# A change to a kernel

A Trainium2 kernel in raw Bass. Each change is traced through the code before it is run; then its result is given, and at the end why.

## The inputs

From the reference program:

~~~python
D_MODEL = 1024
BATCH = 1
SEQ = 512
DEPTH = 2
D_CONV = D_MODEL
CONV_WIDTH = 3
RET_HEADS = 4
RET_QK_DIM = 128
RET_V_DIM = 256
RET_QK = RET_HEADS * RET_QK_DIM
RET_V = RET_HEADS * RET_V_DIM
CHUNK = 128
ROPE_BASE = 10000.0
D_FF = 4 * D_MODEL
EPS = 1e-6
MAX_START = 1024
IN_SIZES = (D_CONV, D_CONV, D_CONV, RET_QK, RET_QK, RET_V, RET_V, D_MODEL, D_MODEL)
D_IN = 3 * D_CONV + 2 * RET_QK + 2 * RET_V + 2 * D_MODEL
DEPTH_2 = 1
GRID_W = 64
CTX_LEN = 256
N_MIXERS = 2
N_MOD = 6
NORM_EPS = 1e-6
NA_HEADS = 16
NA_HEAD_DIM = D_MODEL // NA_HEADS
NA_WIN_H = 8
NA_WIN_W = 16
HY_FILTER_WIDTH = 64
HY_EMB_DIM = 33
HY_BANDS = (HY_EMB_DIM - 1) // 2
HY_SHORT_WIDTH = 3
HY_DECAY_TARGET = 1e-2
HY_SHORT_DECAY_PCT = 0.3
HY_LONG_DECAY_PCT = 1.5
D_FF_2 = 2816
FFN_CONV_WIDTH = 3
_drawn_inputs = setup_inputs
def setup_inputs(seed=0):
    out = dict(first_inputs(seed))
    for name, value in second_inputs(seed + 1).items():
        if name != "x":
            out[name + "_2"] = value
    return out
def setup_inputs(seed=0):
    import zlib
    import numpy as np
    out = dict(_drawn_inputs(seed))
    spreads = {}
    factors = {'ret_norm': 6.576,
     'norm_final': 2.727,
     'l0_norm1_2': 7.842,
     'l0_na_q_gain_2': 8.0,
     'l0_na_k_gain_2': 8.0,
     'l0_na_rpb_2': 8.0,
     'l0_ffn_conv_b_2': 31.567,
     'l0_norm2_2': 8.0}
    for name, (base, spread) in spreads.items():
        noise = np.random.default_rng([zlib.crc32(name.encode()), seed]).standard_normal(out[name].shape)
        drawn = base * np.exp(spread * noise) if base else spread * noise
        out[name] = __import__('jax').numpy.asarray(drawn.astype(out[name].dtype))
    for name, factor in factors.items():
        out[name] = (out[name] * factor).astype(out[name].dtype)
    return out
~~~

## The kernel

This version passes the check below. Parts that the changes do not touch are left out, as marked.

~~~python
from contextlib import ExitStack
import numpy as np
import concourse.bass as bass
from concourse import mybir
F32 = mybir.dt.float32
F32R = mybir.dt.float32r
I32 = mybir.dt.int32
ACT = mybir.ActivationFunctionType
ALU = mybir.AluOpType
AX_X = mybir.AxisListType.X
P = 128
D = 1024
DT = D // P
S = 512
DEPTH = 2
EPS = 1e-6
RING = 4
BLK = DT * P
LOW_COLS = 2 * P
RH, RQK, RV = 4, 128, 256
TOK = S // P
ROPE_BASE = 10000.0
FF = 4 * D
FF_GROUPS = FF // D
# ... lines 25 to 42 left out
LAYER_JOBS = JOB_FF + FF_GROUPS * FF_GROUP_JOBS
# ... lines 44 to 51 left out
LAYER_TILES = TILE_FF + FF_GROUPS * DT
# ... lines 53 to 56 left out
MOD_TILES = 6 * DT
MOD_LAYER = MOD_TILES // DEPTH
MOD_GROUP = MOD_LAYER // FF_GROUPS
MOD_CTX = 2 * DT // FF_GROUPS
MOD_REST = MOD_GROUP - MOD_CTX
MOD_ORDER = [t for g in range(FF_GROUPS) for t in
             [g * MOD_CTX + s for s in range(MOD_CTX)] + [2 * DT + g * MOD_REST + s for s in range(MOD_REST)]]
MOD_ORDER += range(2 * DT + FF_GROUPS * MOD_REST, MOD_TILES)
CTX = 256
GRID_W, GRID_H = 64, S // 64
NH, HD = 16, 64
WIN = 16
CT = CTX // P
TILES = NH // 2
STEPS = TOK
KEYS = 256
# ... lines 73 to 75 left out
REAL_KEYS = [s.stop - s.start for s in REAL]
MASKS = sum(REAL_KEYS)
MASK_OFF = [0, REAL_KEYS[0], REAL_KEYS[0] + REAL_KEYS[1]]
UNIT_KEYS = KEYS + CTX
HEAD_KEYS = S + CTX
# ... lines 81 to 85 left out
V_STARTS = [0, 64, 192, 320, 384]
# ... lines 87 to 95 left out
ATT_JOB = DEPTH * LAYER_JOBS
ATT_ROUND = ATT_JOB // RING
ATT_JOBS = 3 * TILES
WO_JOB = ATT_JOB + ATT_JOBS
# ... lines 100 to 102 left out
ATT_TILE = DEPTH * LAYER_TILES
ATT_EV = DEPTH * EV_LAYER
# ... lines 105 to 110 left out
PAR_FINAL = DEPTH * PAR_LAYER
# ... lines 112 to 117 left out
PAR_BMOD = PAR_CB2 + FF2_T
PAR_BCTX = PAR_BMOD + 2 * MOD_TILES
PAR_FREQ = PAR_BCTX + 4 * DT
PAR_COND = PAR_FREQ + 1
PARAMS = -(-(PAR_COND + 2 * DT) // 8) * 8
HALF_PI = float(np.pi / 2)
PI_LOW = 3.1415925
INV_2PI = float(1.0 / (2.0 * np.pi))
TWO_PI_1 = 6.28125
TWO_PI_2 = 1.9350051879882812e-03
TWO_PI_3 = float(2 * np.pi - 6.28125 - 1.9350051879882812e-03)
ROUND_MAGIC = 12582912.0
# ... lines 130 to 136 stand in the diff
        KB = 1024
        base = -(-nc.sbuf_base // 64) * 64
        def at(name, offset, shape, dt=F32):
            return nc.alloc_sbuf_tensor_at(name, [P, *shape], dt, offset=base + offset)
        def pair(name, offset):
            return (at(name + "_hi", offset, [DT, S], F32R), at(name + "_lo", offset + 16 * KB, [DT, S], F32R),
                    at(name + "_hi_f", offset, [DT, S]), at(name + "_lo_f", offset + 16 * KB, [DT, S]))
        X = at("X", 0, [DT, S])
        H_hi, H_lo, Hf, Hlf = pair("H", 16 * KB)
        A_hi, A_lo, Af, Alf = pair("A", 48 * KB)
        B_hi, B_lo, Bf, Blf = pair("B", 80 * KB)
        C_hi, C_lo, Cf, Clf = pair("C", 112 * KB)
# ... lines 149 to 153 left out
        par = at("par", 204 * KB, [PARAMS])
        ones = at("ones", 204 * KB + 4 * PARAMS, [P])
        mod = at("mod", 204 * KB + 4 * PARAMS + 512, [2 * MOD_TILES])
# ... lines 157 to 159 left out
        mod_ctx = at("mod_ctx", 204 * KB + 4 * PARAMS + 512 + 8 * MOD_TILES + 320, [4 * DT])
        rstd = at("rstd", 207 * KB, [S])
        rstd_sq = at("rstd_sq", 209 * KB, [S])
        token_rstd = at("token_rstd", 211 * KB, [2 * TOK])
# ... lines 164 to 170 left out
        ctx_acc = at("ctx_acc", 106 * KB, [MOD_CTX, P])
        mod_w = at("mod_w", 80 * KB, [MOD_GROUP, BLK])
        ST = at("ST", 112 * KB, [3, 2, S], F32R)
        st_tmp = at("st_tmp", 124 * KB, [2, S])
        V_hi = at("V_hi", 80 * KB, [TOK, RH * RV], F32R)
        V_lo = at("V_lo", 96 * KB, [TOK, RH * RV], F32R)
# ... lines 177 to 183 left out
        weigh_roots = at("weigh_roots", 211 * KB + 128, [DT])
        eps_sq = at("eps_sq", 211 * KB + 192, [1])
        SUM1, SQUARES1 = 2, (0, 1)
        q_hi = at("q_hi", 96 * KB, [2, S], F32R)
        q_lo = at("q_lo", 100 * KB, [2, S], F32R)
        q_lo_f = at("q_lo_f", 100 * KB, [2, S])
        k_hi = at("k_hi", 104 * KB, [2 * HEAD_KEYS + S - CTX], F32R)
        k_lo = at("k_lo", 110 * KB, [2 * HEAD_KEYS + S - CTX], F32R)
        k_lo_f = at("k_lo_f", 110 * KB, [2 * HEAD_KEYS + S - CTX])
        v_sb = at("v_sb", 116 * KB, [2, 7, P])
        prob = at("prob", 123 * KB, [2, S])
        pt = at("pt", 127 * KB, [2, 4, 2, P])
# ... lines 196 to 202 stand in the diff
        vt = at("vt", 94 * KB, [S])
        bias = at("bias", 192 * KB, [BIAS_SLOTS * BIAS_LEN + CTX])
        vt_ctx = at("vt_ctx", 203 * KB, [CTX])
        ctx_sq = at("ctx_sq", 72 * KB, [DT, CTX])
        ctx_sum = at("ctx_sum", 218 * KB, [CTX])
        ctx_root = at("ctx_root", 219 * KB, [CTX])
        gated = at("gated", 112 * KB, [2, S + 2])
        conv = at("conv", 120 * KB, [2, S])
        gains = at("gains", 204 * KB + 4 * PARAMS + 512 + 8 * MOD_TILES + 128, [3 * DT + 8])
        stat = at("stat", 204 * KB + 4 * PARAMS + 512 + 8 * MOD_TILES + 256, [12])
        MIN, SUM, INV, IDLE = 0, 2, 4, 6
# ... lines 214 to 219 stand in the diff
        w_hi_ready = sem("w_hi_ready")
        w_lo_ready = sem("w_lo_ready")
        jobs_done = sem("jobs_done")
        bank_free = sem("bank_free")
        tiles_ready = sem("tiles_ready")
        ev_ready = sem("ev_ready")
        ss_ready = sem("ss_ready")
        ms_ready = sem("ms_ready")
        rt_ready = sem("rt_ready")
        h_scaled = sem("h_scaled")
        h_high = sem("h_high")
        sc_ready = sem("sc_ready")
# ... lines 232 to 239 left out
        mod_read = sem("mod_read")
# ... lines 241 to 243 left out
        u_ready = sem("u_ready")
        ss1_ready = sem("ss1_ready")
        last_squared = sem("last_squared")
        ms1_ready = sem("ms1_ready")
        rt1_ready = sem("rt1_ready")
        ctx_loaded = sem("ctx_loaded")
        ctx_squared = sem("ctx_squared")
        par_loaded = sem("par_loaded")
        decay_loaded = sem("decay_loaded")
        angles_ready = sem("angles_ready")
        sines_ready = sem("sines_ready")
        cond_sig = sem("cond_sig")
# ... lines 256 to 261 stand in the diff
        ctx_ms_ready = sem("ctx_ms_ready")
        ctx_rt_ready = sem("ctx_rt_ready")
        hc_scaled = sem("hc_scaled")
        hc_high = sem("hc_high")
        hc_ready = sem("hc_ready")
        ctx_mm = sem("ctx_mm")
        sq_ready = {kind: sem(f"sq_{kind}_ready") for kind in ("kc", "k", "q")}
        raw_copied = {kind: sem(f"raw_{kind}_copied") for kind in ("kc", "k", "q")}
        sum_ready = {kind: sem(f"sum_{kind}_ready") for kind in ("kc", "k", "q")}
        root_ready = {kind: sem(f"root_{kind}_ready") for kind in ("kc", "k", "q")}
        item_ready = {kind: sem(f"item_{kind}_ready") for kind in ("kc", "k", "q")}
        vt_ready = sem("vt_ready")
        v_mm = sem("v_mm")
# ... lines 275 to 287 left out
        out_stored = sem("out_stored")
        by_group = mod[:, :].rearrange("p (g s w) -> p g s w", s=MOD_GROUP, w=2)
        def vector(which, m=0, who=0):
            if who:
                return mod_ctx[:, (which * DT + m) * 2:(which * DT + m) * 2 + 1]
            at_tile = MOD_ORDER.index(which * DT + m)
            return mod[:, at_tile * 2:at_tile * 2 + 1]
        def all_of(which, who=0):
            if who:
                return mod_ctx[:, 2 * which * DT:2 * (which + 1) * DT].rearrange(
                    "p (g s w) -> p g s w", s=MOD_CTX, w=2)[:, :, :, 0]
            if which < 2:
                g = which * DT // MOD_CTX
# ... lines 301 to 306 stand in the diff
            return ap.rearrange("p (c r) -> p c r", r=GRID_H)
        def job_of(T, kind):
            return ATT_JOB + 3 * T + ("k", "q", "v").index(kind)
        def ctx_values(T):
            return ps[:, CTX_BANK, CTX:2 * CTX] if T else ps[:, OUT_BANK, 0:CTX]
        def ctx_sums(T):
            return ps[:, CTX_BANK, CTX:2 * CTX] if T else ps[:, SUM_BANK, 0:CTX]
        def head_bias(head, kind):
            o = (head % BIAS_SLOTS) * BIAS_LEN + kind * KEYS
            own = bias[:, o:o + KEYS]
            return bass.AP(tensor=own.tensor, offset=own.offset,
                           ap=[list(own.ap[0]), [BIAS_SLOTS * BIAS_LEN - o, 2], [1, KEYS]])
        block = ctx.enter_context(nc.Block())
        @block.sync
        def _(sp):
# ... lines 322 to 325 left out
            def load_rounds(first, last):
                with sp.Fori(first, last) as i:
# ... lines 328 to 354 left out
        def _(pool):
# ... lines 356 to 363 left out
            def low_rounds(first, last):
                with pool.Fori(first, last) as i:
# ... lines 366 to 385 left out
            pool.wait_ge(late_loaded, 16 * LATE)
# ... lines 387 to 399 left out
        def _(pe):
            def product(dst, w, xs, start, stop):
                for a, (l, r) in enumerate(((0, 0), (0, 1), (1, 0))):
                    mm = nc.tensor.matmul(dst, w[l], xs[r], start=start and a == 0, stop=stop and a == 2)
                return mm
            def job(n, q, hi, lo, tiles, kt=DT):
                pe.wait_ge(w_lo_ready, n + 1)
                pe.wait_ge(bank_free, n + 1)
                for k in range(kt):
                    if tiles is not None:
                        pe.wait_ge(tiles_ready, tiles + (k + 1))
                    mm = product(ps[:, q, :], (w_hi[:, q, k * P:(k + 1) * P], w_lo[:, q, k * P:(k + 1) * P]),
                                 (hi[:, k, :], lo[:, k, :]), k == 0, k == kt - 1)
                mm.then_inc(jobs_done, 1)
            def jobs(n0, count, hi, lo, tiles, kt=DT):
                with pe.Fori(0, count // RING) as i:
                    for q in range(RING):
                        job(n0 + i * RING + q, q, hi, lo, tiles, kt)
# ... lines 418 to 423 stand in the diff
                nc.tensor.matmul(ps[:, NORM_BANK, :], ones[:, :], E[:, SUMSQ, :], start=True,
                                 stop=True).then_inc(ms_ready, 1)
            def value_jobs(L, n0, tiles):
                pe.wait_ge(bank_free, n0 + RING)
                for i in range(V_JOBS // RING):
                    if i == 1:
                        pe.wait_ge(rt_ready, 2 * L + 1)
                        if L:
                            pe.wait_ge(mod_read, L)
                    for q in range(RING):
                        if i == 0 and q == 2:
                            norm_sum(2 * L, True)
                        pe.wait_ge(w_lo_ready, n0 + i * RING + (q + 1))
                        for kk in range(V_TILES):
                            k = q * V_TILES + kk
                            pe.wait_ge(tiles_ready, tiles + (k + 1))
                            for t in range(TOK):
                                mm = product(ps[:, i * TOK + t, :],
# ... lines 442 to 444 left out
                        mm.then_inc(jobs_done, 1)
            def attention(L, n):
                def g_job(m):
                    job(n + JOB_G + m, m % RING, H_hi, H_lo, L * LAYER_TILES + TILE_H)
                def scores(u):
                    h, j = divmod(u, TOK)
# ... lines 451 to 459 left out
                def values(u):
                    h, j = divmod(u, TOK)
# ... lines 462 to 465 left out
                    for t in range(2):
                        v = slice((2 * h + t) * P, (2 * h + t + 1) * P)
                        mm = product(ps[:, O_BANKS[h % 2] + t, j * P:S], (V_hi[:, j, v], V_lo[:, j, v]),
                                     (ST[:, u % 3, 0, 0:n], ST[:, u % 3, 1, 0:n]), j == 0, j == TOK - 1)
                    mm.then_inc(pv_done, 1)
                def variance(h):
# ... lines 472 to 474 left out
                    nc.tensor.matmul(ps[:, VAR_BANK, :], ones[:, :], Alf[:, h, :], start=True, stop=False)
                    nc.tensor.matmul(ps[:, VAR_BANK, :], ones[:, :], Alf[:, RH + h, :], start=False,
                                     stop=True).then_inc(var_ready, 1)
                units = RH * TOK
# ... lines 479 to 482 left out
                for u in range(units):
# ... lines 484 to 486 left out
                    if u % TOK == 1 and u > TOK:
                        variance(u // TOK - 1)
# ... lines 489 to 497 left out
            pe.sem_inc(mod_used, 1)
            for L in range(DEPTH):
# ... lines 500 to 518 left out
                for g in range(FF_GROUPS):
                    hi, lo = ((A_hi, A_lo), (C_hi, C_lo))[g % 2]
                    ng = n + JOB_FF + g * FF_GROUP_JOBS
                    if g == 0:
                        job(ng, 0, H_hi, H_lo, tiles + TILE_H2)
                        norm_sum(2 * L + 1)
                        for m in range(1, DT):
                            job(ng + m, m % RING, H_hi, H_lo, tiles + TILE_H2)
                    elif L == DEPTH - 1 and g == FF_GROUPS - 1:
                        for m in range(DT):
                            job(ng + m, m % RING, H_hi, H_lo, tiles + TILE_H2)
                            if m == 3:
                                pe.wait_ge(ctx_ss_ready, 1)
                                nc.tensor.matmul(ps[:, NORM_BANK, 0:CTX], ones[:, :], ctx_sum[:, :], start=True,
                                                 stop=True).then_inc(ctx_ms_ready, 1)
                    else:
# ... lines 535 to 549 stand in the diff
                return w_hi[:, q, k * P:(k + 1) * P], w_lo[:, q, k * P:(k + 1) * P]
            def dense(T, kind, first, last):
                n = job_of(T, kind)
                if first == 0:
                    pe.wait_ge(w_lo_ready, n + 1)
                    if kind == "k" and T:
                        pe.wait_ge(sq_ready["q"], T)
                    if kind == "q" and T:
                        pe.wait_ge(vt_ready, 2 * T)
                    if kind == "v":
                        pe.wait_ge(sq_ready["k"], T + 1)
                for k in range(first, last):
                    if T == 0 and kind == "k":
                        pe.wait_ge(tiles_ready, ATT_TILE + (k + 1))
                    mm = product(ps[:, n % 2, :], weight_tiles(n, k), (H_hi[:, k, :], H_lo[:, k, :]),
                                 k == 0, k == DT - 1)
                if last == DT:
                    mm.then_inc(jobs_done, 1)
            def dense_ctx(T, kind):
# ... lines 569 to 579 left out
                for k in range(DT):
                    if T == 0 and kind == "k":
                        pe.wait_ge(hc_ready, k + 1)
                    mm = product(dst, weight_tiles(n, k), (HC_hi[:, k, :], HC_lo[:, k, :]), k == 0, k == DT - 1)
                mm.then_inc(ctx_mm, 1)
            def head_sums(T, kind):
                pe.wait_ge(sq_ready[kind], T + 1)
                if kind == "kc":
                    dst, src = ctx_sums(T), sq_kc
                    pe.wait_ge(vt_ready, 2 * T)
                elif kind == "k":
                    dst, src = ps[:, SUM_BANK, :], sq_k
# ... lines 592 to 594 left out
                else:
                    dst, src = ps[:, SUM_BANK, :], sq_q
                    pe.wait_ge(root_ready["k"], T + 1)
                nc.tensor.matmul(dst, block_sb[:, :], src[:, :], start=True, stop=True).then_inc(sum_ready[kind], 1)
            def turn_values(T, part):
# ... lines 600 to 604 left out
                for c, tile in enumerate(range(4) if part == 0 else range(4, 7)):
                    if tile < len(V_STARTS):
                        src = vt[:, V_STARTS[tile]:V_STARTS[tile] + P]
                    else:
                        src = vt_ctx[:, (tile - 5) * P:(tile - 4) * P]
                    mm = nc.tensor.transpose(ps[:, SUM_BANK, c * P:(c + 1) * P], src, ident_sb[:, :])
                mm.then_inc(v_mm, 1)
            def scores(g):
# ... lines 613 to 619 left out
                first = (T % 2) * HEAD_KEYS + KEY0[i]
                for a, (l, r) in enumerate(((0, 0), (0, 1), (1, 0))):
                    for head in range(2):
                        rows = slice(HD * head, HD * head + HD)
                        mm = nc.tensor.matmul(
                            ps[:, SCORE_BANKS[head], :], (q_hi, q_lo)[l][rows, T % 2, i * P:(i + 1) * P],
                            (k_hi, k_lo)[r][rows, first:first + 2 * step].rearrange("p (a n) -> p a n", n=step)[:, :, 0:KEYS],
                            start=a == 0, stop=a == 2)
                        if a == 2:
                            mm.then_inc(s_ready, 1)
            def turn(g, head):
# ... lines 631 to 633 left out
                for c, at_col in enumerate(CHUNK_COLS[g % STEPS]):
                    mm = nc.tensor.transpose(ps[:, TURN_BANK, c * P:(c + 1) * P], prob[:, head, at_col:at_col + P],
                                             ident_sb[:, :])
                mm.then_inc(turned, 1)
            def weigh(T, side):
# ... lines 639 to 645 left out
                for c, tile in enumerate((VX0, VX1, SHARED_V[side])):
# ... lines 647 to 649 left out
                for t, (tile, rows) in enumerate(OWN_V[side]):
                    for head in range(2):
                        mm = nc.tensor.matmul(ps[cols[head], OUT_BANK, o0 + t * P:o0 + (t + 1) * P],
                                              v_sb[rows, T % 2, tile, cols[head]], pt[rows, head, 3, t, :],
                                              start=False, stop=t == 1)
                mm.then_inc(weighed, 1)
            def output(m, first, last):
                if first == 0:
# ... lines 658 to 664 left out
                for k in range(first, last):
                    pe.wait_ge(o_split, k + 1)
                    mm = product(ps[:, m, :], weight_tiles(WO_JOB + m, k), (B_hi[:, k, :], A_lo[:, k, :]),
                                 k == 0, k == DT - 1)
                if last == DT:
                    mm.then_inc(jobs_done, 1)
            def split_sum(v, last, count):
                pe.wait_ge(ss_ready, v + 1)
                nc.tensor.matmul(ps[:, NORM_BANK, :], ones[:, :], E[:, SUMSQ, :], start=True, stop=False)
                pe.wait_ge(last, count)
                nc.tensor.matmul(ps[:, NORM_BANK, :], ones[:, :], E[:, 0, :], start=False,
                                 stop=True).then_inc(ms_ready, 1)
            dense_ctx(0, "k")
# ... lines 678 to 683 stand in the diff
            dense_ctx(0, "v")
            head_sums(0, "kc")
            dense_ctx(1, "k")
            for k in range(DT):
                dense(0, "k", k, k + 1)
                dense(0, "q", k, k + 1)
            head_sums(0, "k")
            dense(0, "v", 0, DT)
            head_sums(0, "q")
            dense(1, "k", 0, DT)
            turn_values(0, 0)
            dense(1, "q", 0, 2)
# ... lines 696 to 770 left out
            for k in range(DT):
                mm = product(ps[:, 0, :], (wo_hi[:, k * P:(k + 1) * P], wo_lo[:, k * P:(k + 1) * P]),
                             (B_hi[:, k, :], A_lo[:, k, :]), k == 0, k == DT - 1)
            mm.then_inc(jobs_done, 1)
            for m in range(WO_AHEAD + 1, DT):
                job(WO_JOB + m, m % RING, B_hi, A_lo, None)
            split_sum(2 * DEPTH + 1, last_squared, 1)
            n, tile = FF2_ROUND * RING, ATT_TILE + 2 * DT
            for g, kt in enumerate(FF2_GROUPS):
                hi, lo = ((A_hi, A_lo), (B_hi, B_lo))[g % 2]
                if g == 0:
                    pe.wait_ge(w_lo_ready, n + 2)
                    pe.wait_ge(bank_free, n + 2)
                    for k in range(DT):
                        pe.wait_ge(tiles_ready, ATT_TILE + DT + k + 1)
                        for q in range(2):
                            mm = product(ps[:, q, :], weight_tiles(n + q, k), (H_hi[:, k, :], H_lo[:, k, :]),
                                         k == 0, k == DT - 1)
                            if k == DT - 1:
                                mm.then_inc(jobs_done, 1)
# ... lines 791 to 799 left out
        def _(act):
            act.dma_start(par[:, :], params).then_inc(par_loaded, 16)
# ... lines 802 to 822 left out
            def gate(r, s, src, dst):
                act.wait_ge(bank_free, r * RING + (s + 1 + RING))
                nc.scalar.activation(dst, src, ACT.Sigmoid).then_inc(ev_ready, 1)
# ... lines 826 to 830 left out
            def root(v, dst, by_token=False):
                act.wait_ge(ms_ready, v + 1)
                if by_token:
                    nc.scalar.activation(token_rstd[:, :], ps[:, TOKEN_BANK, 0:2 * TOK], ACT.Sqrt, bias=eps[:, :],
# ... lines 835 to 837 left out
            def stream_high(m, base, L):
                nc.scalar.activation(H_hi[:, m, :], X[:, m, :], ACT.Copy,
                                     scale=par[:, base + L * PAR_LAYER + m:base + L * PAR_LAYER + m + 1]).then_inc(h_high, 1)
# ... lines 841 to 863 left out
            def high_parts(v, shift):
                for m in range(DT):
                    act.wait_ge(h_scaled, v * DT + (m + 1))
                    nc.scalar.activation(H_hi[:, m, :], Hlf[:, m, :], ACT.Identity,
                                         bias=vector(shift, m)).then_inc(h_high, 1)
            act.wait_ge(par_loaded, 32)
            for j in range(X_PARTS):
                part = slice(j * X_PART, (j + 1) * X_PART)
                act.wait_ge(x_loaded[j], 16)
                for m in range(j * X_PART, (j + 1) * X_PART):
                    stream_high(m, PAR_NORM1, 0)
                if j < RING - 1:
                    first_high(j)
# ... lines 877 to 882 stand in the diff
                if L == 0:
                    act.wait_ge(angles_ready, 1)
                    nc.scalar.activation(rope[:, 0, :], Cf[:, 4, :], ACT.Sin).then_inc(sines_ready, 1)
                    nc.scalar.activation(rope[:, 1, :], Cf[:, 5, :], ACT.Sin).then_inc(sines_ready, 1)
                phase(r + JOB_V // RING + 1, (V_JOBS + QK_JOBS) // RING - 1)
                for m in range(EARLY_G):
                    ahead(r + JOB_G // RING, m)
                    gate(r + JOB_G // RING, m, early[:, m, :], early[:, EARLY_G + m, :])
                for h in range(RH):
                    act.wait_ge(pv_done, L * (RH * TOK) + TOK * (h + 1))
                    for t in range(2):
                        nc.scalar.activation(Clf[:, 2 * h + t, :], ps[:, O_BANKS[h % 2] + t, :], ACT.Copy)
                        sq = nc.scalar.activation(Alf[:, h + RH * t, :], ps[:, O_BANKS[h % 2] + t, :], ACT.Square)
# ... lines 896 to 908 left out
                for g in range(FF_GROUPS):
                    rg = r + (JOB_FF + g * FF_GROUP_JOBS) // RING
                    act.wait_ge(mod_used, L * FF_GROUPS + g + 1)
                    act.dma_start(mod_w[:, :, :], mod_weights[L * FF_GROUPS + g]).then_inc(mod_loaded, 16)
# ... lines 913 to 915 left out
                    elif L == DEPTH - 1 and g == FF_GROUPS - 1:
# ... lines 917 to 933 left out
                    if g < FF_GROUPS - 1:
                        phase(rg + DT // RING, DT // RING)
                    else:
                        for m in range(DT):
                            ahead(rg + (DT + m) // RING, m % RING)
                            if L < DEPTH - 1:
                                stream_parts(rg * RING + DT, m, PAR_NORM1, L + 1)
                            else:
                                if m < 6:
                                    ctx_high(2 + m)
                                final_parts(rg * RING + DT, m)
            act.wait_ge(jobs_done, ATT_JOB + RING)
# ... lines 946 to 952 stand in the diff
            def projected(T, kind):
                if kind == "kc":
                    return ps[:, CTX_BANK, 0:CTX], k_lo_f[:, (T % 2) * HEAD_KEYS + S:(T % 2 + 1) * HEAD_KEYS]
                if kind == "k":
                    return ps[:, job_of(T, kind) % 2, :], k_lo_f[:, (T % 2) * HEAD_KEYS:(T % 2) * HEAD_KEYS + S]
                return ps[:, job_of(T, kind) % 2, :], q_lo_f[:, T % 2, :]
            def squares(T, kind):
                src, raw = projected(T, kind)
                if kind == "kc":
                    act.wait_ge(ctx_mm, 2 * T + 1)
                else:
                    act.wait_ge(jobs_done, job_of(T, kind) + RING + 1)
                if T:
                    act.wait_ge(item_ready[kind], T)
                nc.scalar.activation(raw, src, ACT.Copy).then_inc(raw_copied[kind], 1)
                nc.scalar.activation(squared[kind][:, :], src, ACT.Square).then_inc(sq_ready[kind], 1)
            def head_roots(T, kind):
                act.wait_ge(sum_ready[kind], T + 1)
                src = ctx_sums(T) if kind == "kc" else ps[:, SUM_BANK, :]
                nc.scalar.activation(squared[kind][:, :], src, ACT.Sqrt, bias=eps[:, :],
# ... lines 973 to 989 left out
            act.wait_ge(ms_ready, 2 * DEPTH + 1)
# ... lines 991 to 1050 left out
            root(2 * DEPTH + 1, E[:, ROOT, :])
            high_parts(1, SH2)
            r, m0 = FF2_ROUND, 0
            for g, kt in enumerate(FF2_GROUPS):
                def gate(r, i, s):
# ... lines 1056 to 1062 left out
                    nc.scalar.activation(conv[:, t, :], conv[:, t, :], ACT.Gelu,
                                         bias=par[:, bass.ds(m + PAR_CB2, 1)]).then_inc(ev_ready, 1)
# ... lines 1065 to 1073 left out
        def _(dve):
# ... lines 1075 to 1081 left out
            def column(base, L, m=0):
                return par[:, bass.ds(L * PAR_LAYER + m + base, 1)]
            def job_done(r, q):
                dve.wait_ge(jobs_done, r * RING + (q + 1 + RING))
            def sum_squares(m):
# ... lines 1087 to 1091 left out
                return V.tensor_tensor(E[:, SUMSQ, :], E[:, SUMSQ, :], E[:, 0, :], ALU.add)
# ... lines 1093 to 1096 left out
            def stream_square(v, m):
                dve.wait_ge(sq_done, (v - 1) * DT + (m + 1))
                if m:
                    return V.tensor_tensor(E[:, SUMSQ, :], E[:, SUMSQ, :], E[:, SQUARES[m % 2], :], ALU.add)
            def add_to_stream(r, i, q):
                job_done(r, q)
                m = i * RING + q
                V.tensor_tensor(X[:, m, :], X[:, m, :], ps[:, q, :], ALU.add).then_inc(bank_free, 1)
# ... lines 1105 to 1108 left out
            def finish_last(m):
                fence()
                if m < DT - 1:
                    last = stream_square(2 * DEPTH, m)
# ... lines 1113 to 1115 left out
                if m:
                    last = V.tensor_tensor(early[:, SUM1, :], early[:, SUM1, :], early[:, SQUARES1[m % 2], :], ALU.add)
# ... lines 1118 to 1127 left out
            V.memset(ones[:, :], 1.0)
            V.memset(eps[:, :], EPS)
            V.memset(eps_sq[:, :], EPS * EPS)
            def add_square(m):
# ... lines 1132 to 1134 left out
                return V.tensor_tensor(E[:, SUMSQ, :], E[:, SUMSQ, :], Hf[:, m, :], ALU.add)
            def angles():
                V.tensor_copy(Cf[:, 0, :], z_pos[:, :])
                fence()
                V.tensor_scalar(Cf[:, 0, :], Cf[:, 0, :], par[:, PAR_FREQ:PAR_FREQ + 1], None, ALU.mult)
            def full_turns(shift):
                fence()
                V.tensor_scalar(Cf[:, 1, :], Cf[:, 0, :], INV_2PI, shift, ALU.mult, ALU.add)
                fence()
                V.tensor_scalar(Cf[:, 1, :], Cf[:, 1, :], ROUND_MAGIC, None, ALU.add)
                fence()
                V.tensor_scalar(Cf[:, 1, :], Cf[:, 1, :], -ROUND_MAGIC, None, ALU.add)
            def reduced(which):
                fence()
                V.scalar_tensor_tensor(out=Cf[:, 2, :], in0=Cf[:, 1, :], scalar=-TWO_PI_1, in1=Cf[:, 0, :],
                                       op0=ALU.mult, op1=ALU.add)
                fence()
                V.scalar_tensor_tensor(out=Cf[:, 3, :], in0=Cf[:, 1, :], scalar=-TWO_PI_2, in1=Cf[:, 2, :],
                                       op0=ALU.mult, op1=ALU.add)
                fence()
                V.scalar_tensor_tensor(out=Cf[:, 2, :], in0=Cf[:, 1, :], scalar=-TWO_PI_3, in1=Cf[:, 3, :],
                                       op0=ALU.mult, op1=ALU.add)
                fence()
                if which == 0:
                    V.tensor_scalar(Cf[:, 2, :], Cf[:, 2, :], HALF_PI, None, ALU.add)
# ... lines 1160 to 1164 left out
            pair_sum = lambda dst, a, b: V.tensor_tensor(Af[:, dst:dst + 2, :], Af[:, a:a + 2, :], Af[:, b:b + 2, :], ALU.add)
# ... lines 1166 to 1184 left out
            V.tensor_tensor(E[:, SUMSQ, :], Af[:, 0, :], Af[:, 1, :], ALU.add).then_inc(ss_ready, 1)
            def scaled_gains(which_of):
                for which, who, gain in which_of:
                    fence()
                    a = 2 if which == SC2 else who
                    V.scalar_tensor_tensor(out=gains[:, a * DT:(a + 1) * DT].rearrange("p (g s) -> p g s", s=MOD_CTX),
                                           in0=all_of(which, who), scalar=1.0,
                                           in1=par[:, gain:gain + DT].rearrange("p (g s) -> p g s", s=MOD_CTX),
                                           op0=ALU.add, op1=ALU.mult)
            for L in range(DEPTH):
                r = L * (LAYER_JOBS // RING)
                if L == 0:
                    reduced(0)
                    dve.wait_ge(cond_sig, 1)
                    V.tensor_tensor(cond[:, :, :].rearrange("p k c -> p (k c)"), cond[:, :, :].rearrange("p k c -> p (k c)"),
                                    par[:, PAR_COND:PAR_COND + 2 * DT], ALU.mult)
                invert_root(2 * L, True)
                if L == 0:
                    full_turns(0.0)
                    reduced(1)
                for i in range(V_JOBS // RING):
                    job_done(r + (JOB_V // RING + i), RING - 1)
                    for t in range(TOK):
                        bank = ps[:, i * TOK + t, :].rearrange("p (h v) -> p h v", v=RV)
                        V.tensor_reduce(small[:, 0:2], bank, AX_X, ALU.add)
# ... lines 1210 to 1212 left out
                        for h in range(2):
                            last = V.tensor_scalar(Cf[:, 0, h * RV:(h + 1) * RV], bank[:, h, :], small[:, 2 + h:3 + h],
                                                   token_rstd[:, 2 * t:2 * t + 1], ALU.add, ALU.mult)
# ... lines 1216 to 1228 left out
                for i in range(QK_JOBS // RING):
                    for q in range(RING):
# ... lines 1231 to 1238 left out
                        V.tensor_tensor(Alf[:, m, :], Cf[:, 0, :], Cf[:, 1, :], ALU.add)
# ... lines 1240 to 1242 left out
                for u in range(RH * TOK):
                    h, j = divmod(u, TOK)
                    n = S - j * P
                    dve.wait_ge(sc_ready, L * (RH * TOK) + (u + 1))
                    if u >= 3:
                        dve.wait_ge(pv_done, L * (RH * TOK) + (u - 2))
                    V.tensor_tensor(st_tmp[:, u % 2, 0:n], ps[:, RET_BANKS[u % 3], 0:n], decay_sb[:, h, 0:n], ALU.mult)
                    split(st_tmp[:, u % 2, 0:n], ST[:, u % 3, 0, 0:n], ST[:, u % 3, 1, 0:n], st_ready)
                for i in range(G_JOBS // RING):
                    for q in range(RING):
# ... lines 1253 to 1269 left out
                        if m == 0:
                            dve.wait_ge(pv_done, (L + 1) * (RH * TOK))
                        split(Clf[:, m, :], C_hi[:, m, :], C_lo[:, m, :])
                V.memset(z[:, :, 0:2], 0.0)
                with dve.Fori(0, DT // RING) as i:
                    for t in range(RING):
# ... lines 1276 to 1287 left out
                        V.scalar_tensor_tensor(out=Af[:, 5, :], in0=z[:, t % 2, 1:S + 1],
                                               scalar=column(PAR_CONV + DT, L, m), in1=Af[:, 4, :],
                                               op0=ALU.mult, op1=ALU.add)
                        fence()
                        V.scalar_tensor_tensor(out=Af[:, 4, :], in0=z[:, t % 2, 0:S],
                                               scalar=column(PAR_CONV, L, m), in1=Af[:, 5, :],
                                               op0=ALU.mult, op1=ALU.add)
# ... lines 1295 to 1308 left out
                with dve.Fori(0, PAIR_JOBS // RING) as i:
                    for q in range(0, RING, 2):
# ... lines 1311 to 1316 left out
                        V.tensor_tensor(Alf[:, m, :], Cf[:, 4, :], Alf[:, m, :], ALU.add)
# ... lines 1318 to 1330 left out
                def ctx_low(m):
                    dve.wait_ge(hc_high, m + 1)
                    V.scalar_tensor_tensor(out=HC_lo[:, m, :], in0=HC_lo_f[:, m, :], scalar=vector(SH1, m, 1),
                                           in1=HC_hi[:, m, :].bitcast(F32), op0=ALU.add,
                                           op1=ALU.subtract).then_inc(hc_ready, 1)
                def ff_up(rg, hi, lo, lo_f, context=False):
                    with dve.Fori(0, 1 if context else DT // RING) as i:
                        for s in range(DT if context else RING):
                            q, m = s % RING, i * RING + s
                            if context and s == 2:
                                dve.wait_ge(ctx_squared, 1)
                                V.tensor_reduce(ctx_sum[:, :], ctx_sq[:, :, :].rearrange("p k t -> p t k"), AX_X,
                                                ALU.add).then_inc(ctx_ss_ready, 1)
# ... lines 1344 to 1355 left out
                def mod_step(g, k):
                    if k == 0:
                        dve.wait_ge(mod_loaded, (L * FF_GROUPS + g + 1) * 16)
                    sums = [(0, MOD_GROUP, mod_w[:, :, 0:P])]
                    if L == 0:
                        sums.insert(0, (1, MOD_CTX, ctx_acc[:, :, :]))
                    for who, tiles, acc in sums:
                        if k == 0:
                            step = V.tensor_scalar(acc, mod_w[:, 0:tiles, 0:P], cond[:, 0, who:who + 1], None, ALU.mult)
                            fence()
                        else:
                            step = V.scalar_tensor_tensor(out=acc, in0=mod_w[:, 0:tiles, k * P:(k + 1) * P],
                                                          scalar=cond[:, k, who:who + 1], in1=acc,
                                                          op0=ALU.mult, op1=ALU.add)
                    return step
                def ff_down(rg, g):
                    last_group = g == FF_GROUPS - 1
                    gain = lambda m: column(PAR_NORM1 + m, L + 1)
                    for m in range(DT):
# ... lines 1375 to 1380 left out
                        elif L == DEPTH - 1:
                            if m < 6:
                                ctx_block(2 + m)
                            if m == 6:
                                ctx_low(DT - 1)
                            if m:
                                finish_last(m - 1)
                        elif m:
                            finish_stream(2 * L + 2, m - 1, gain)
                    if last_group and L == DEPTH - 1:
                        finish_last(DT - 1)
                    elif last_group:
                        finish_stream(2 * L + 2, DT - 1, gain).then_inc(ss_ready, 1)
                for g in range(FF_GROUPS):
                    rg = r + (JOB_FF + g * FF_GROUP_JOBS) // RING
# ... lines 1396 to 1408 stand in the diff
                    V.tensor_tensor(both_gains[:, DT:2 * DT], par[:, PAR_FINAL:PAR_FINAL + DT],
                                    par[:, PAR_FINAL:PAR_FINAL + DT], ALU.mult)
                    fence()
                    V.tensor_scalar(both_gains[:, DT:2 * DT], both_gains[:, DT:2 * DT], EPS, None,
                                    ALU.add).then_inc(both_ready, 1)
                else:
                    scaled_gains(((SC2, 0, PAR_N2),))
            V.tensor_scalar(gains[:, 3 * DT:3 * DT + 1], par[:, PAR_QG:PAR_QG + 1], -HD ** -0.5, None, ALU.mult)
            def adaptive(v, gain0, shift):
                dve.wait_ge(rt_ready, v + 1)
                V.reciprocal(E[:, ROOT, :], E[:, ROOT, :])
                fence()
# ... lines 1421 to 1428 left out
            def shifted_low(m, count, shift):
                dve.wait_ge(h_high, (DEPTH * 2 + (shift == SH2)) * DT + count + 1)
                V.scalar_tensor_tensor(out=H_lo[:, m, :], in0=Hlf[:, m, :], scalar=vector(shift, m),
                                       in1=H_hi[:, m, :].bitcast(F32), op0=ALU.add,
                                       op1=ALU.subtract).then_inc(tiles_ready, 1)
            def first_stream():
                dve.wait_ge(rt_ready, 2 * DEPTH + 1)
# ... lines 1436 to 1445 left out
            def final_norm(m):
# ... lines 1447 to 1450 left out
                V.scalar_tensor_tensor(out=X[:, m, :], in0=X[:, m, :], scalar=par[:, PAR_FINAL + m:PAR_FINAL + m + 1],
# ... lines 1452 to 1459 left out
            def item_parts(T, kind):
                if kind == "q":
                    return [x[:, T % 2, :] for x in (q_lo_f, q_hi, q_lo)]
                first = (T % 2) * HEAD_KEYS + (S if kind == "kc" else 0)
                return [x[:, first:first + (CTX if kind == "kc" else S)] for x in (k_lo_f, k_hi, k_lo)]
            def item_scaled(T, kind):
                root, gain = {"kc": (sq_kc, par[:, PAR_KG:PAR_KG + 1]), "k": (sq_k, par[:, PAR_KG:PAR_KG + 1]),
# ... lines 1467 to 1476 left out
            def least(g):
                T, i = divmod(g, STEPS)
                for head in range(2):
# ... lines 1480 to 1483 left out
                    V.tensor_tensor_reduce(prob[:, head, :].rearrange("p (a n) -> p a n", n=KEYS),
                                           ps[:, SCORE_BANKS[head], :].rearrange("p (a n) -> p a n", n=KEYS),
                                           head_bias(2 * T + head, KIND[i]), 1.0, BIG, ALU.add, ALU.min,
# ... lines 1487 to 1497 left out
            def values_turned(T, part):
                first, count = 4 * part, 4 - part
                dve.wait_ge(v_mm, 2 * T + part + 1)
                V.tensor_copy(v_sb[:, T % 2, first:first + count, :].rearrange("p a v -> p (a v)"),
                              ps[:, SUM_BANK, 0:count * P]).then_inc(v_ready, 1)
# ... lines 1503 to 1547 left out
            for i in range(DT // RING):
                for q in range(RING):
                    m = i * RING + q
                    job_done(WO_ROUND + i, q)
                    V.scalar_tensor_tensor(out=by_column(X[:, m, :]), in0=in_columns(ps[:, q, :]), scalar=vector(G1, m),
                                           in1=by_column(X[:, m, :]), op0=ALU.mult, op1=ALU.add).then_inc(bank_free, 1)
# ... lines 1554 to 1559 left out
            adaptive(2 * DEPTH + 1, 2 * DT, SH2)
            r, m0 = FF2_ROUND, 0
            for g, kt in enumerate(FF2_GROUPS):
                hi, lo, lo_f = ((A_hi, A_lo, Alf), (B_hi, B_lo, Blf))[g % 2]
                with dve.Fori(0, 2 * kt // RING) as i:
                    for t in range(2):
                        m = i * 2 + (m0 + t)
                        col = lambda tap: par[:, bass.ds(m + (PAR_CONV2 + tap * FF2_T), 1)]
# ... lines 1568 to 1571 left out
                        V.scalar_tensor_tensor(out=conv[:, t, :], in0=gated[:, t, 0:S], scalar=col(0), in1=conv[:, t, :],
                                               op0=ALU.mult, op1=ALU.add)
                        fence()
                        V.scalar_tensor_tensor(out=conv[:, t, :], in0=gated[:, t, 2:S + 2], scalar=col(2),
                                               in1=conv[:, t, :], op0=ALU.mult, op1=ALU.add).then_inc(conv_ready, 1)
# ... lines 1577 to 1583 left out
                for i in range(DT // RING):
                    for q in range(RING):
                        m = i * RING + q
                        job_done(r + i, q)
                        add = V.scalar_tensor_tensor(out=X[:, m, :], in0=ps[:, q, :], scalar=vector(G2, m),
                                                     in1=X[:, m, :], op0=ALU.mult, op1=ALU.add)
                        add.then_inc(bank_free, 1)
# ... lines 1591 to 1596 left out
def hybrid_stream(w_in, w_conv_out, w_ret_out, w_o, w_up, w_down):
    t = tiles_of(w_in)
    conv_b, conv_c, conv_u = t[0:DT], t[DT:2 * DT], t[2 * DT:3 * DT]
    at = 3 * DT
# ... lines 1601 to 1605 left out
    both = lambda *parts: np.stack(parts, 1).reshape(-1, P, D)
    blocks = [v, qk, g, both(conv_c, conv_u, conv_b), both(gate_b, tiles_of(w_ret_out)),
              both(gate_a, tiles_of(w_conv_out)), tiles_of(w_o)]
    for i in range(FF_GROUPS):
# ... lines 1610 to 1632 left out
def key_masks():
    masks = []
    for tile, kind in ((0, 0), (1, 1), (3, 2)):
        qc = tile * (P // GRID_H) + np.arange(P) // GRID_H
        kc = (KEY0[tile] + np.arange(KEYS)) // GRID_H
        first = np.clip(qc - WIN // 2, 0, GRID_W - WIN)[:, None]
        masks.append(np.where((kc >= first) & (kc < first + WIN), 0.0, MASKED)[:, REAL[kind]])
# ... lines 1640 to 1648 left out
def parameters(a):
    layers = [np.concatenate([columns(a["norm_mix"][l]), columns(a["norm_mlp"][l]), columns(a["ret_norm"][l]),
                              columns(a["conv_w"][l].reshape(-1))], 1) for l in range(DEPTH)]
# ... lines 1652 to 1662 left out
def kernel(**inputs):
# ... lines 1664 to 1666 left out
    blocks = [hybrid_stream(*(a[n][l] for n in ("w_in", "w_conv_out", "w_ret_out", "w_o", "w_up", "w_down")))
              for l in range(DEPTH)]
    blocks.append(attention_stream(a["l0_na_w_qkv_2"], a["l0_na_w_o_2"], a["l0_ffn_w_up_2"], a["l0_ffn_w_down_2"]))
    mod_blocks = tiles_of(a["l0_w_mod_2"])[MOD_ORDER].reshape(-1, MOD_GROUP, P, D).transpose(0, 2, 1, 3)
# ... lines 1671 to 1691 left out
~~~

## The check

Each version is built for the chip and then run in the instruction-level simulator with its race detector on. The run must end, and the outputs must be finite and agree with the reference within bounds. A version can fail by a data race, a semaphore race, a deadlock, NaN or inf, wrong values, a read of memory that it has not written, or a refusal by the build. The simulator fills memory that was never written with NaN and refuses most reads of bytes that still belong to an earlier tile.

## Change 1, to the kernel above

~~~diff
--- before.py
+++ after.py
@@ -130,7 +130,7 @@
 def build(nc, x, ctx_in, weights, mod_weights, params, positions, decay, key_mask, rpb, block_ones, ident, out):
     ROUNDS = weights.shape[0] // RING
     X_PARTS, X_PART = DT // 2, 2
-    LATE = 3
+    LATE = 2
     ctx = ExitStack()
     with ctx:
         sem = lambda name: ctx.enter_context(nc.semaphore(name))
@@ -196,7 +196,7 @@
         toeplitz = at("toeplitz", 135 * KB, [2, REACH])
         mask_sb = at("mask_sb", 137 * KB, [MASKS])
         block_sb = at("block_sb", 137 * KB + 4 * MASKS, [P])
-        ident_sb = at("ident_sb", 137 * KB + 4 * (MASKS + P), [P])
+        ident_sb = at("ident_sb", 221 * KB, [P])
         sq_q = at("sq_q", 137 * KB + 4 * (MASKS + 2 * P), [S])
         sq_kc = at("sq_kc", 139 * KB + 4 * (MASKS + 2 * P), [CTX])
         sq_k = at("sq_k", 78 * KB, [S])
@@ -214,6 +214,7 @@
         CTX_BANK, SUM_BANK, SCORE_BANKS, TURN_BANK, OUT_BANK = 2, 3, (4, 5), 6, 7
         ps = ctx.enter_context(nc.psum_tensor("ps", [P, 8, 512], F32))
         NORM_BANK, MOD_BANK, TOKEN_BANK = 4, 5, 6
+        mod_turns = ps[:, MOD_BANK:MOD_BANK + 3, :].rearrange("p b (s n) -> p (b s) n", n=P)
         RET_BANKS, VAR_BANK = (4, 5, 1), 0
         O_BANKS = (2, 6)
         w_loaded = [sem(f"w_loaded{q}") for q in range(RING)]
@@ -256,6 +257,8 @@
         mod_loaded = sem("mod_loaded")
         mod_summed = sem("mod_summed")
         mod_used = sem("mod_used")
+        mod_reduced = sem("mod_reduced")
+        ident_loaded = sem("ident_loaded")
         late_loaded = sem("late_loaded")
         toep_loaded = [sem("toep_loaded0"), sem("toep_loaded1")]
         ctx_ss_ready = sem("ctx_ss_ready")
@@ -301,6 +304,8 @@
                 return by_group[:, g:g + DT // MOD_CTX, 0:MOD_CTX, 0]
             first = MOD_ORDER.index(which * DT)
             return mod[:, 2 * first:2 * (first + DT)].rearrange("p (g s w) -> p g s w", s=MOD_CTX, w=2)[:, :, :, 0]
+        def by_tile(ap, first, count, offset=0):
+            return ap[:, offset + 2 * first:offset + 2 * (first + count)].rearrange("p (s w) -> p s w", w=2)[:, :, 0]
         def by_column(ap):
             return ap.rearrange("p (r c) -> p c r", c=GRID_W)
         def in_columns(ap):
@@ -418,6 +423,8 @@
             def norm_sum(v, by_token=False):
                 pe.wait_ge(ss_ready, v + 1)
                 if by_token:
+                    if v:
+                        pe.wait_ge(mod_reduced, v // 2 * FF_GROUPS)
                     for t in range(TOK):
                         nc.tensor.matmul(ps[:, TOKEN_BANK, 2 * t:2 * t + 2], E[:, SUMSQ, t * P:(t + 1) * P],
                                          ones[:, 0:2], start=True, stop=True)
@@ -535,15 +542,15 @@
                         jobs(ng, DT, H_hi, H_lo, tiles + TILE_H2)
                     jobs(ng + DT, DT, hi, lo, tiles + TILE_FF + g * DT)
                     pe.wait_ge(mod_summed, L * FF_GROUPS + g + 1)
-                    for s in range(MOD_GROUP):
-                        at_col = (g * MOD_GROUP + s) * 2
-                        mm = nc.tensor.matmul(ps[:, MOD_BANK, at_col:at_col + 2], mod_w[:, s, 0:P],
-                                              ones[:, 0:2], start=True, stop=True)
+                    if L == 0 and g == 0:
+                        pe.wait_ge(ident_loaded, 16)
+                    pe.wait_ge(mod_reduced, L * FF_GROUPS + g)
+                    summed = [mod_w[:, s, 0:P] for s in range(MOD_GROUP)]
                     if L == 0:
-                        for s in range(MOD_CTX):
-                            at_col = (g * MOD_CTX + s + MOD_LAYER) * 2
-                            mm = nc.tensor.matmul(ps[:, MOD_BANK, at_col:at_col + 2],
-                                                  ctx_acc[:, s, :], ones[:, 0:2], start=True, stop=True)
+                        summed += [ctx_acc[:, s, :] for s in range(MOD_CTX)]
+                    for s, src in enumerate(summed):
+                        mm = nc.tensor.transpose(ps[:, MOD_BANK + s // TOK, s % TOK * P:(s % TOK + 1) * P], src,
+                                                 ident_sb[:, :])
                     mm.then_inc(mod_used, 1)
             def weight_tiles(n, k):
                 q = n % RING
@@ -678,6 +685,7 @@
             pe.wait_ge(ctx_rt_ready, 1)
             split_sum(2 * DEPTH, sq_done, 2 * DEPTH * DT)
             pe.wait_ge(ss1_ready, 1)
+            pe.wait_ge(mod_reduced, DEPTH * FF_GROUPS)
             nc.tensor.matmul(ps[:, TOKEN_BANK, :], ones[:, :], early[:, SUM1, :], start=True,
                              stop=True).then_inc(ms1_ready, 1)
             pe.wait_ge(late_loaded, 16 * LATE)
@@ -877,6 +885,7 @@
                 nc.scalar.activation(Af[:, part, :], X[:, part, :], ACT.Square).then_inc(x_squared, 1)
             nc.scalar.activation(cond[:, :, :], par[:, PAR_COND:PAR_COND + 2 * DT], ACT.Sigmoid).then_inc(cond_sig, 1)
             act.dma_start(decay_sb[:, :, :], decay).then_inc(decay_loaded, 16)
+            act.dma_start(ident_sb[:, :], ident).then_inc(ident_loaded, 16)
             for L in range(DEPTH):
                 r = L * (LAYER_JOBS // RING)
                 norm_round(r + JOB_V // RING, 2 * L, True)
@@ -946,7 +955,6 @@
             act.wait_ge(mod_used, DEPTH * FF_GROUPS + 1)
             act.dma_start(mask_sb[:, :], key_mask).then_inc(late_loaded, 16)
             act.dma_start(block_sb[:, :], block_ones).then_inc(late_loaded, 16)
-            act.dma_start(ident_sb[:, :], ident).then_inc(late_loaded, 16)
             for side in range(2):
                 act.dma_start(toeplitz[:, side, :], rpb[side]).then_inc(toep_loaded[side], 16)
             squared = {"kc": sq_kc, "k": sq_k, "q": sq_q}
@@ -1396,13 +1404,19 @@
                     ff_up(rg, *((A_hi, A_lo, Alf) if g % 2 == 0 else (C_hi, C_lo, Clf)),
                           context=L == DEPTH - 1 and g == FF_GROUPS - 1)
                     ff_down(rg + DT // RING, g)
-                dve.wait_ge(mod_used, L * FF_GROUPS + (FF_GROUPS + 1))
-                lanes = L * (2 * MOD_LAYER)
-                V.tensor_tensor(mod[:, lanes:lanes + 2 * MOD_LAYER], ps[:, MOD_BANK, 0:2 * MOD_LAYER],
-                                par[:, lanes + PAR_BMOD:lanes + PAR_BMOD + 2 * MOD_LAYER], ALU.add)
+                    dve.wait_ge(mod_used, L * FF_GROUPS + g + 2)
+                    first = (L * FF_GROUPS + g) * MOD_GROUP
+                    reduced = V.tensor_reduce(by_tile(mod, first, MOD_GROUP), mod_turns[:, 0:MOD_GROUP, :], AX_X, ALU.add)
+                    if L == 0:
+                        reduced = V.tensor_reduce(by_tile(mod_ctx, g * MOD_CTX, MOD_CTX),
+                                                  mod_turns[:, MOD_GROUP:MOD_GROUP + MOD_CTX, :], AX_X, ALU.add)
+                    reduced.then_inc(mod_reduced, 1)
+                fence()
+                own = by_tile(mod, L * MOD_LAYER, MOD_LAYER)
+                V.tensor_tensor(own, own, by_tile(par, L * MOD_LAYER, MOD_LAYER, PAR_BMOD), ALU.add)
                 if L == 0:
-                    V.tensor_tensor(mod_ctx[:, :], ps[:, MOD_BANK, 2 * MOD_LAYER:2 * MOD_LAYER + 4 * DT],
-                                    par[:, PAR_BCTX:PAR_BCTX + 4 * DT], ALU.add).then_inc(mod_read, 1)
+                    own = by_tile(mod_ctx, 0, 2 * DT)
+                    V.tensor_tensor(own, own, by_tile(par, 0, 2 * DT, PAR_BCTX), ALU.add).then_inc(mod_read, 1)
                     scaled_gains(((SC1, 0, PAR_N1), (SC1, 1, PAR_N1)))
                     fence()
                     V.tensor_tensor(both_gains[:, 0:DT], gains[:, 0:DT], par[:, PAR_FINAL:PAR_FINAL + DT], ALU.mult)
~~~

### Trace

1. Hunks in order.
   - `LATE` goes from 3 to 2.
   - `ident_sb` moves to 221 KB.
   - `mod_turns` views PSUM banks 5 to 7 as 12 slots of 128.
   - Semaphores `mod_reduced` and `ident_loaded` are new, as is the helper `by_tile`.
   - `norm_sum` by token waits on `mod_reduced` when v is not 0.
   - The ones-matmuls into `MOD_BANK` become transposes of `mod_w` and `ctx_acc`.
   - PE waits for `mod_reduced` 8 before the `TOKEN_BANK` matmul.
   - The `ident` DMA moves to the start of ACT.
   - DVE reduces after each group and adds the bias at the end of the layer.

2. Constants: DT=8, MOD_TILES=48, MOD_LAYER=24, MOD_GROUP=6, MOD_CTX=4, TOK=4. In layer 0 `summed` has 10 entries. Slots 0-3 land in bank 5, 4-7 in bank 6, 8-9 in bank 7. In layer 1 six entries use banks 5 and 6. In `mod_turns`, b steps 512 and s steps 128, so (b s) merges with step 128 and slot s matches the write at bank 5+s//4, column s%4*128. Every transpose output stays inside one bank.

3. Does the arithmetic agree? The old matmul gave, at partition n, the sum over p of `mod_w[p,s,n]`. The transpose puts `mod_w[p,s,n]` at partition n, column p, and the reduce over X adds the 128 columns. It is the same sum.
   - Group g writes mod at columns 2*((4L+g)*6+s), the old lane 0. For L=1, g=0 the first tile is 24, which matches `lanes`=48.
   - Context group g writes `mod_ctx` at 2*(4g+s), again as before.
   - The odd lanes are now left unwritten. `vector` takes the single column at_tile*2, and `all_of` ends in `[:, :, :, 0]`. The new adds take lane 0 as well, so no printed reader touches an odd lane.
   - The bias slice starts at PAR_BMOD+2*24L, the old lane 0.

4. PSUM bits. Each transpose starts afresh, and several share a bank. The Trainium skill (PSUM page) says clearing affects bits and not data, and that packed transposes are harmless because nothing accumulates. All outputs here are disjoint, and no later matmul accumulates onto them.

5. Operand rules. The source, `ident_sb` and PSUM are all fp32, as in `turn_values`. The reduce has one PSUM input [P,6,128] or [P,4,128] and an fp32 SBUF output [P,6] or [P,4] with step 2. The first reduce crosses from bank 5 to 6, the second from 6 to 7. The Trainium skill (Advanced Engine Details) allows one instruction to read several PSUM banks.

6. Counting `mod_used`: `pe.sem_inc` gives 1, and each group adds 1. DVE waits for 4L+g+2, which is 2 for the first group, 5 for L=0 g=3 and 9 for the last. The total is 9. ACT's wait for 4L+g+1 before overwriting `mod_w` still follows the PE read. `mod_step` of the next group rewrites `ctx_acc` only after the next `mod_loaded`, and now after the reduce too.

7. Counting `mod_reduced`: one increment per group, attached to the last reduce. PE waits for 4L+g before writing: 0, 1, 2, 3 and then 4 at L=1 g=0. So DVE's read of group g-1 completes before PE overwrites banks 5 to 7. The total is 8, as the last wait asks.

8. Can these waits cross? PE in group g finishes the down jobs, then needs `mod_summed` and the previous reduction. DVE reaches reduction g after `ff_down(g)`, whose banks come from those same down jobs. The line that increments `mod_summed` is left out. The old PE wait on it stood at the same place, and before this DVE wait. DVE reduced g-1 before `ff_up(g)`, so PE's need is older than DVE's. At L=1 g=3 PE issues the transposes before `dense_ctx(0, "k")`, so DVE's wait for 9 does not need PE's later wait for 8. No cycle appears.

9. Who else holds banks 6 and 7?
   - Retention writes O_BANKS 2,3,6,7, and ACT reads them into `Clf` and `Alf`. PE runs `variance` and the return product on those results before the FF, so the readers precede group 0.
   - `product` in `value_jobs` uses bank i*TOK+t. For L=1, i=0 touches banks 0-3. i=1 touches banks 4-7 behind `pe.wait_ge(mod_read, L)`, and that increment follows all four reductions on DVE.
   - `norm_sum(2, True)` writes bank 6 during i=0, before `mod_read`. Its new wait is v//2*4 = 4, the complete set of layer 0 reductions. DVE reaches the last of them after its `ss_ready` increment and needs only `mod_used` 5, already issued by PE.
   - FF jobs use m%RING, banks 0-3. The norm and context sums use bank 4.

10. After layer 1: `dense_ctx(0, "k")` uses bank 2 and `split_sum` uses bank 4. The `TOKEN_BANK` matmul stands behind `mod_reduced` 8. `dense_ctx(0, "v")` to bank 7 and the scores in banks 4 and 5 come later on PE, behind the same wait. No collision shows.

11. DVE hazards. The final in-place add reads the columns of the last reduce, and `fence()` stands between. The context add reads `mod_ctx`, covered by the same fence. `scaled_gains` opens each pass with a `fence()`, so its reads of both adds are covered. For L=1 the branch with `SC2` begins with that fence as well.

12. Name clash: `reduced` is already a function in the DVE body, and the new assignment rebinds it. The calls `reduced(0)` and `reduced(1)` stand under `if L == 0`, ahead of the group loop. At L=1 neither is reached, and no printed later line calls it. The rebind is harmless.

13. `ident_sb`. Its DMA increments `ident_loaded` by 16, and PE waits for 16 before the first transpose. Later PE uses follow in order. `late_loaded` now has two DMAs, mask and block, and the waits ask for 16*2. The semaphores agree.

14. Space at 221 KB. The tile takes 512 bytes, to 221.5 KB above `base`. The highest printed neighbour, `ctx_root`, ends at 219+1 = 220 KB. The active size is 224 KiB, so it fits if `base` is at most 2.5 KB, a value that is not printed. The left-out allocations (`early`, `small`, `cond` and others) might reach 221 KB, and nothing printed places one there. This stays an open risk without evidence of a fault.

15. Weighing. The riskiest new accesses are the transposes into banks 6 and 7, which other phases share. They are closed by `pe.wait_ge(mod_reduced, v // 2 * FF_GROUPS)`, by the existing `mod_read` wait and by the wait for 8. Counts, lanes and sums all agree. The expectation is a pass, with the unseen space around 221 KB as the remaining doubt.

Verdict before the run: it passes the check (chance of passing: 85 in 100).

### Result

The version passed the check. It also gave the right result on a Trainium2 chip.

## Why change 1 passed

A near version failed with a data race:

~~~text
PsumBankConflict: PSUM bank conflict (core 0): PE WRITE(ps) and the earlier DVE READ(ps) both use PSUM bank 6, partitions 0-31, and nothing orders them: the earlier instruction is DVE instruction #635 and engine PE is only synchronized with DVE instructions through #633.
Prior Instruction I-13446 : DVE TensorReduce out=[dt.float32@mod_ctx_77_set+24:[[32, 128], [2, 4]]] in=[dt.float32@ps_set+3328:[[4096, 128], [128, 4], [1, 128]]] op=AluOpType.add axis=AxisListType.X  update:S[mod_reduced]++1
[cut]
~~~

From that version to this one:

~~~diff
--- before.py
+++ after.py
@@ -424,4 +424,6 @@
                 pe.wait_ge(ss_ready, v + 1)
                 if by_token:
+                    if v:
+                        pe.wait_ge(mod_reduced, v // 2 * FF_GROUPS)
                     for t in range(TOK):
                         nc.tensor.matmul(ps[:, TOKEN_BANK, 2 * t:2 * t + 2], E[:, SUMSQ, t * P:(t + 1) * P],
~~~

The easiest place to break is bank 6. `TOKEN_BANK` is 6, and `mod_turns` now spreads the transposes over banks 5 to 7.

At L=0, g=3 the DVE context reduce reads slots 6 to 9. Slot 6 starts at 5*512+6*128=3328, the offset in the message, and `mod_ctx` offset 24 is 2*3*4. These reads cover banks 6 and 7.

In the next layer `norm_sum(2, True)` writes bank 6 with the `ones` matmuls before PE waits on `mod_read` at i=1. Its older wait, `pe.wait_ge(ss_ready, v + 1)`, is met by an increment in `ff_down`, which DVE issues before the two reduces. In the near version PE is therefore ordered only through DVE #633 (likely that increment), while the read is #635.

The added `pe.wait_ge(mod_reduced, v // 2 * FF_GROUPS)` asks for 1*4=4. The fourth increment sits on that very context reduce, so the matmul follows it.

The rule comes from the message, and the PSUM page agrees: two engines must not use one bank and quadrant at once. The other crossings have waits too: `mod_reduced` at `L * FF_GROUPS + g` before each set of transposes, and at 8 before the later `TOKEN_BANK` matmul.

The trace in hindsight. The forecast was right. Step 9 decided it: it found the bank 6 write ahead of `mod_read`, saw that the last reductions come after the `ss_ready` increment, and closed it with the wait for 4. The near version's message confirms that pair. Step 7's count, one increment per group and 8 in all, holds on recount. The result settles step 14's doubt about the unprinted `base` and neighbours at 221 KB. Step 8 leaned on the left-out line that increments `mod_summed`, and step 9's retention part on left-out lines of `attention`; the run showed no deadlock or conflict there.

To carry over. When a change spreads a PSUM buffer over more banks, list every other access to the added banks, reads included, and check that each is ordered against the new accesses of other engines: a later write must be ordered behind the last new reader, not behind an increment the reading engine makes earlier.
